# A change to a kernel

A Trainium2 kernel in raw Bass. Each change is traced through the code before it is run; then its result is given, and at the end why.

## The inputs

From the reference program:

~~~python
D_MODEL = 1024
BATCH = 1
SEQ = 256
DEPTH = 1
D_MIX = D_MODEL
LRU_WIDTH = D_MIX // 4
LRU_BLOCKS = 4
LRU_CONV = 4
LRU_C = 8.0
HG_HEADS = 4
HG_DK = 64
HG_DV = 64
HG_CHUNK = 64
ATT_HEADS = 8
ATT_HD = 64
MOBA_BLOCK = 256
MOBA_TOPK = 3
Q_BLOCK = 64
D_FF = 4 * D_MODEL
EPS = 1e-6
NEG = -1e30
TINY = 1e-30
SPLITS = (LRU_WIDTH, LRU_WIDTH,
          HG_HEADS * HG_DK, HG_HEADS * HG_DK, HG_HEADS * HG_DV, HG_HEADS * HG_DV,
          ATT_HEADS * ATT_HD, ATT_HEADS * ATT_HD, ATT_HEADS * ATT_HD)
D_IN = sum(SPLITS)
D_OUT_CAT = LRU_WIDTH + HG_HEADS * HG_DV + ATT_HEADS * ATT_HD
GLA_HEADS = 4
GLA_DK = 128
GLA_DV = 256
GLA_RANK = 16
GLA_TAU = 16.0
GLA_CHUNK = 64
GLA_QK = GLA_HEADS * GLA_DK
GLA_V = GLA_HEADS * GLA_DV
SGU_GROUPS = 8
SGU_CH = D_MODEL // SGU_GROUPS
SGU_W = SGU_GROUPS * SGU_CH
SGU_CHUNK = 128
PEER_HEADS = 8
PEER_NKEYS = 128
PEER_NEXP = PEER_NKEYS * PEER_NKEYS
PEER_DQ = 256
PEER_TOPK = 16
PEER_BLOCK = 128
IN_WIDTH = sum(IN_SIZES)
def setup_inputs(seed=0):
    out = dict(first_inputs(seed))
    for name, value in second_inputs(seed + 1).items():
        if name != "x":
            out[name + "_2"] = value
    return out
def setup_inputs(seed=0):
    import zlib
    import numpy as np
    out = dict(_drawn_inputs(seed))
    spreads = {}
    factors = {'lru_ba': 8.0,
     'lru_bx': 8.0,
     'hg_norm_w': 4.724,
     'lru_out_norm': 2.936,
     'b_ada_2': 4.011,
     'norm1_w_2': 8.0,
     'b_alpha_2': 8.0,
     'gla_norm_w_2': 8.0,
     'sgu_ln_w_2': 8.0,
     'sgu_ln_b_2': 8.0,
     'sgu_b_2': 8.0,
     'norm2_w_2': 8.0,
     'peer_w_q_2': 8.0,
     'peer_keys1_2': 8.0,
     'peer_keys2_2': 8.0,
     'peer_down_2': 8.0,
     'peer_up_2': 8.0,
     'final_norm_w_2': 2.818}
    for name, (base, spread) in spreads.items():
        noise = np.random.default_rng([zlib.crc32(name.encode()), seed]).standard_normal(out[name].shape)
        drawn = base * np.exp(spread * noise) if base else spread * noise
        out[name] = __import__('jax').numpy.asarray(drawn.astype(out[name].dtype))
    for name, factor in factors.items():
        out[name] = (out[name] * factor).astype(out[name].dtype)
    return out
~~~

## The kernel

This version passes the check below. Parts that the changes do not touch are left out, as marked.

~~~python
import concourse.bass as bass
from concourse import mybir
from concourse.alu_op_type import AluOpType as ALU
from contextlib import ExitStack
import numpy as np
F32 = mybir.dt.float32
F32R = mybir.dt.float32r
U32 = mybir.dt.uint32
BF16 = mybir.dt.bfloat16
ACT = mybir.ActivationFunctionType
AX = mybir.AxisListType
P = 128
D = 1024
T = 256
TT = T // P
# ... lines 16 to 19 left out
R = 4
N_IN_F, N_IN_M, N_WOUT, N_FFN, N_IN2_F, N_IN2_M, N_WOUT2, N_WQ, N_PEER = 16, 8, 8, 32, 8, 48, 8, 16, NEXP_ROWS
T_IN_F = 0
T_IN_M = T_IN_F + N_IN_F
T_WOUT = T_IN_M + N_IN_M
T_FFN = T_WOUT + N_WOUT
T_IN2_F = T_FFN + 2 * N_FFN
T_IN2_M = T_IN2_F + N_IN2_F
T_WOUT2 = T_IN2_M + N_IN2_M
T_WQ = T_WOUT2 + N_WOUT2
# ... lines 30 to 40 left out
    before = GROUPS[:GROUPS.index(group)]
    if not before or group == "peer":
        return None
    last = before[-1]
    return ("turned_xg", turn(last[:-2], 4, bank + 1)) if last in TRANSPOSES else (READ_OUT[last], bank + 1)
def acc_filled(group, bank):
    before = GROUPS[:GROUPS.index(group)]
# ... lines 48 to 55 left out
LEVELS = [1, 2, 4, 8, 16, 32, 64]
# ... lines 57 to 76 left out
def build(nc, x, stream, ada, cols, rows, lru_w, hgmask, causal, alibi, iota, walr, wup, sguw, keys, out):
    ctx = ExitStack()
    with ctx:
# ... lines 80 to 82 left out
        def S(name):
            if name not in sems:
                sems[name] = ctx.enter_context(nc.semaphore(name))
            return sems[name]
# ... lines 87 to 128 left out
        zM = take(2048, TT, D)
        y = take(2048, TT, D)
        adar = take(4096, R, 1024)
        lw = take(256, 4, 64)
        c8 = take(2)
        tiny = take(16)
        xc, la, lb_, lc, ld, gy = (take(512, 2, T) for _ in range(6))
        ri = take(1024, 4, T)
        hk, hq, hb, h1, h2 = (take(512, 2, T) for _ in range(5))
        hdec = take(1024, 2, 512)
        hQ = take(1024, 2, 512)
        hK = take(1024, 2, 512)
# ... lines 141 to 147 left out
        sg = xg_[:, 1536:2048].rearrange("p (a b) -> p a b", a=2)
# ... lines 149 to 154 left out
        adar2 = arena[:, top[0] - 4096:top[0]].rearrange("p (r n) -> p r n", r=R)
# ... lines 156 to 193 left out
        bank = [ctx.enter_context(nc.psum_tensor(f"bank{i}", [P, 512], F32)) for i in range(8)]
# ... lines 195 to 208 left out
        def _(sp):
            def tile(slot, row, free):
                if free is not None:
                    sp.wait_ge(lo_done, free)
                sp.dma_start(raw[:, slot, :], stream[bass.ds(row, P), :]).then_inc(raw_full[slot], 16)
# ... lines 214 to 219 left out
            sp.dma_start(lw.rearrange("p a b -> p (a b)"), lru_w).then_inc(S("consts1_in"), 16)
            sp.dma_start(msk.rearrange("p a b -> p (a b)").bitcast(U32), hgmask).then_inc(S("consts1_in"), 16)
            sp.dma_start(tmp, rows[:, 0:D].to_broadcast([P, D])).then_inc(S("consts1_in"), 16)
            sp.dma_start(ali, alibi).then_inc(S("consts1_in"), 16)
            sp.dma_start(gate1, rows[:, 5 * D:6 * D].to_broadcast([P, D])).then_inc(S("gate1_b"), 16)
            for n in range(R):
                sp.dma_start(adar[:, n, :], ada[n * P:(n + 1) * P, :]).then_inc(ada_full[n], 16)
            def ada_loads(a, b):
                with sp.Fori(0, (b - a) // R) as i:
                    for u in range(R):
                        sp.wait_ge(ada_used, i * R + (a - R + u + 1))
                        sp.dma_start(adar[:, u, :], ada[bass.ds(i * (R * P) + (a + u) * P, P), :])\
                            .then_inc(ada_full[u], 16)
# ... lines 233 to 248 stand in the diff
            sp.dma_start(wupt, wup).then_inc(S("consts2_in"), 16)
            sp.dma_start(rw.rearrange("p a b -> p (a b)"), rows[:, 2 * D:4 * D].to_broadcast([P, 2 * D]))\
                .then_inc(S("consts2_in"), 16)
            sp.dma_start(sgw.rearrange("p a b -> p (a b)"), sguw).then_inc(S("consts2_in"), 16)
            sp.dma_start(gla_w, rows[:, D:2 * D].to_broadcast([P, D])).then_inc(S("consts2_in"), 16)
            sp.dma_start(caus, causal).then_inc(S("consts2_in"), 16)
            with sp.Fori(0, (T_IN2_M + 40 - T_IN2_F - 8) // R) as i:
                for u in range(R):
                    tile(u, i * (R * P) + (T_IN2_F + 8 + u) * P, i * R + (T_IN2_F + 8 - R + u + 1))
            sp.wait_ge(S("mod_done"), 1)
            sp.dma_start(gate2, rows[:, 6 * D:7 * D].to_broadcast([P, D])).then_inc(S("gate2_b"), 16)
# ... lines 260 to 276 stand in the diff
            sp.dma_start(g_spill, gate2).then_inc(S("spilled"), 16)
            sp.wait_ge(S("spilled"), 32)
# ... lines 279 to 281 left out
            with sp.Fori(0, (T_UP + HALF - T_WQ) // R) as i:
                for u in range(R):
                    tile(u, i * (R * P) + (T_WQ + 8 + u) * P, i * R + (T_WQ + 8 - R + u + 1))
# ... lines 285 to 288 left out
            sp.dma_start(fin_w, rows[:, 4 * D:5 * D].to_broadcast([P, D])).then_inc(S("last_in"), 16)
            with sp.Fori(0, (T_END - T_UP - HALF - 8) // R) as i:
# ... lines 291 to 297 left out
        def _(pool):
            def lo(slot, count):
                pool.wait_ge(hi_done, count)
                nc.gpsimd.tensor_tensor(wlo[:, slot, :], raw[:, slot, :], whi[:, slot, :].bitcast(F32),
                                        ALU.subtract).then_inc(lo_done, 1)
            def los(a, b):
                with pool.Fori(0, (b - a) // R) as i:
                    for u in range(R):
                        lo((a + u) % R, i * R + (a + u + 1))
# ... lines 307 to 315 left out
            own(nc.gpsimd.memset(hQ[:, :, :].rearrange("p a b -> p (a b)"), 0.0))
            own(nc.gpsimd.memset(hK[:, :, :].rearrange("p a b -> p (a b)"), 0.0))
            own.sync()
            nc.gpsimd.memset(ones, 1.0).then_inc(S("ones_set"), 1)
            own.sync()
# ... lines 321 to 327 stand in the diff
            los(T_WOUT + R, T_FFN + R)
            rstd(S("squares"), squared("mlp"), s_(SS["mlp"]), rs("mlp"), 2, 1.0 / D, S("roots"))
            los(T_FFN + R, T_IN2_F + R)
            rstd(S("squares"), squared("fin"), s_(SS["fin"]), rs("fin"), 2, 1.0 / D, S("roots"))
            rstd(S("squares"), squared("in2"), s_(SS["n1"]), rs("n1"), 2, 1.0 / D, S("roots"))
            los(T_IN2_F + R, T_IN2_M + 16 + R)
            rstd(S("squares"), squared("sgv"), s_(SS["sgv"]), rs("sgv"), 2, 1.0 / D, S("roots"))
            los(T_IN2_M + 16 + R, T_IN2_M + 44 + R)
            rstd(S("gla_ss"), 8, gss, grs, 8, 1.0 / 256, S("roots"))
            los(T_IN2_M + 44 + R, T_WOUT2 + R)
            los(T_WOUT2 + R, T_WQ + R)
            rstd(S("squares"), squared("wq"), s_(SS["n2"]), rs("n2"), 2, 1.0 / D, S("roots"))
            los(T_WQ + R, T_END)
            rstd(S("squares"), squared("last"), s_(SS["last"]), rs("last"), 2, 1.0 / D, S("roots"))
        @block.scalar
        def _(act):
            def hi(slot, group, used):
                act.wait_ge(raw_full[slot], group * 16 + 16)
                if used is not None:
                    act.wait_ge(tile_used, used)
                nc.scalar.activation(whi[:, slot, :], raw[:, slot, :], ACT.Copy).then_inc(hi_done, 1)
            def his(a, b):
                with act.Fori(0, (b - a) // R) as i:
                    for u in range(R):
                        hi((a + u) % R, i + (a + u) // R, i * R + (a + u + 1 - R))
# ... lines 353 to 364 left out
            for n in range(R):
                hi(n, 0, None)
            upper("mix")
            act.wait_ge(S("col_in"), 16)
# ... lines 369 to 382 stand in the diff
            for c in range(2):
                last = nc.scalar.activation(ri[:, 2 + c, :], bank[5][:, c * T:(c + 1) * T], ACT.Sigmoid,
# ... lines 385 to 390 stand in the diff
                nc.scalar.activation(src, src, ACT.Ln, bias=1.0).then_inc(S("hf_ln"), 1)
            def level_dec(l):
                act.wait_ge(S("h_diff"), l + 1)
                if l == 7:
                    nc.scalar.activation(hdec[:, 1, 0:256], hdec[:, 1, 0:256], ACT.Exp, scale=-1.0)
                    nc.scalar.activation(hdec[:, 1, 256:512].rearrange("p (c t) -> p c t", c=2), hb[:, :, P:T],
                                         ACT.Exp).then_inc(S("h_dec"), 1)
                else:
                    d = hdec[:, l % 2, :].rearrange("p (a two h) -> p a two h", two=2, h=LEVELS[l])
                    nc.scalar.activation(d[:, :, 0, :], d[:, :, 0, :], ACT.Exp, scale=-1.0)
                    nc.scalar.activation(d[:, :, 1, :], d[:, :, 1, :], ACT.Exp).then_inc(S("h_dec"), 1)
# ... lines 402 to 411 left out
            for h in range(8):
# ... lines 413 to 415 left out
                if h == 2:
                    act.wait_ge(S("la_done"), 1)
                    nc.scalar.activation(lb_, la, ACT.Exp)
                    nc.scalar.activation(lc, la, ACT.Tanh).then_inc(S("a_done"), 1)
# ... lines 420 to 425 stand in the diff
            act.wait_ge(S("att_y"), 2)
# ... lines 427 to 430 left out
            his(T_WOUT + R, T_FFN + R)
# ... lines 432 to 440 left out
            def units(base, count, func, name):
                def his_of(i, n0):
                    for n in (base + 3 + n0 * 2, base + 4 + n0 * 2):
                        hi(n % R, i + n // R if i is not None else n // R,
                           i * R + (n + 1 - R) if i is not None else n + 1 - R)
                unit(0, base + 1, None, func, name)
                hi((base + 4) % R, (base + 4) // R, base + 1)
                unit(1, base + 2, None, func, name)
                his_of(None, 1)
                with act.Fori(0, (count - 2) // 2) as j:
# ... lines 451 to 454 left out
                hi(n % R, n // R, n + 1 - R)
            units(T_FFN, N_FFN, ACT.Relu, "ffn")
# ... lines 457 to 464 left out
            def read_out(group, tiles_end, dst, func, sum_to=None):
                for b in range(4):
                    if b < 3:
                        act.wait_ge(acc_ready, acc_filled(group, b))
# ... lines 469 to 473 left out
                    last.then_inc(S(READ_OUT[group]), 1)
# ... lines 475 to 497 left out
            nc.scalar.activation(xn, mr, ACT.Sigmoid).then_inc(S("r_sig"), 1)
# ... lines 499 to 563 left out
        def _(pe):
            def f_tile(slot, count, dst, turned=None):
                pe.wait_ge(lo_done, count)
                for k in range(KC):
                    if turned and k % 2 == 0:
                        pe.wait_ge(S("turned_lo"), turn(turned, 4, k // 2 + 1))
# ... lines 570 to 574 left out
            def m_tile(slot, count, ah, al, group=None, start=False, final=False):
                pe.wait_ge(lo_done, count)
                start = start or group is not None
                for b in range(4):
                    tt, half = b // 2, b % 2
                    cs = slice(half * 512, (half + 1) * 512)
                    ts = slice(tt * P, (tt + 1) * P)
                    if group is not None:
                        name, n = acc_freed(group, b)
# ... lines 584 to 587 left out
                    if b == 3:
# ... lines 589 to 596 stand in the diff
            def transposes(group, name, src):
                pe.wait_ge(S("unturned"), turn(name, 2, 2))
                for b in range(4):
                    freed = acc_freed(group, b)
# ... lines 601 to 615 left out
            with pe.Fori(0, N_IN_F // R - 1) as i:
# ... lines 617 to 628 stand in the diff
                    for j in range(2):
                        k = 2 * m + j
                        last = nc.tensor.matmul(bank[6 + g % 2][:, :], sil[:, k:k + 1].to_broadcast([P, P]),
                                                ring[:, n % R, j * 512:(j + 1) * 512],
                                                start=(k == 0), stop=(k == KC - 1))
                    last.then_inc(ada_used, 1)
                ada_at[0] += count
            def a_scores(h):
                ps = slice(64 * (h % 2), 64 * (h % 2) + 64)
                if h:
                    pe.wait_ge(S("a_max"), h)
                q_, k_ = zF[ps, 8 + h // 2, :], zF[ps, 12 + h // 2, :]
                nc.tensor.matmul(bank[3][:, 0:128], q_[:, 0:P], k_[:, 0:P], start=True, stop=True)
                nc.tensor.matmul(bank[3][:, 128:384], q_[:, P:T], k_, start=True, stop=True)\
# ... lines 643 to 651 left out
            def a_values(h):
                pe.wait_ge(S("a_pT"), h + 1)
                v_ = slice(512 + 64 * h, 512 + 64 * h + 64)
                o_ = slice(64 * h, 64 * h + 64)
                nc.tensor.matmul(bank[0][:, o_], pT[:, h % 2, 0:128], zM[:, 0, v_], start=True, stop=True)
                nc.tensor.matmul(bank[1][:, o_], pT[:, h % 2, 128:256], zM[:, 0, v_], start=True, stop=False)
# ... lines 658 to 664 stand in the diff
                    pe.wait_ge(S("h_acc"), 2 * l)
                if l == 8:
                    for c in range(2):
                        for odd in range(2):
                            ps = slice(64 * odd, 64 * odd + 64)
                            cs = slice(c * P, (c + 1) * P)
                            last = nc.tensor.matmul(bank[4 + odd][:, cs], hdec[ps, 1, 0:256][:, cs],
                                                    hdec[ps, 1, 256:512][:, cs], start=True, stop=True)
                            if c:
                                last.then_inc(S("h_sc"), 1)
                    return
                src_k, src_q = (hK[:, (l - 1) % 2, :], hQ[:, (l - 1) % 2, :]) if l else \
                    (hk.rearrange("p a b -> p (a b)"), hq.rearrange("p a b -> p (a b)"))
                for n in range(4):
                    tt, c = n // 2, n % 2
                    for odd in range(2):
                        ps = slice(64 * odd, 64 * odd + 64)
                        cs = slice(c * T + tt * P, c * T + (tt + 1) * P)
                        last = nc.tensor.matmul(bank[4 + odd][:, n * P:(n + 1) * P], src_k[ps, cs],
                                                src_q[ps, cs], start=True, stop=True)
                        if n == 3:
                            last.then_inc(S("h_sc"), 1)
            pe.wait_ge(S("in_m"), 4)
# ... lines 688 to 703 stand in the diff
                    a_scores(l + 1)
# ... lines 705 to 708 left out
                ada_tiles(l % 2)
            pe.wait_ge(S("lru_h"), 1)
            for tt in range(TT):
                for c in range(2):
                    last = nc.tensor.transpose(bank[3][:, tt * T + c * P:tt * T + (c + 1) * P],
                                               xc[:, c, tt * P:(tt + 1) * P], ident[:, :])
            last.then_inc(S("lru_tr"), 1)
            pe.wait_ge(S("h_acc"), 18)
            for tt in range(TT):
                for h in range(4):
                    dst = bank[5][:, tt * T + h * 64:tt * T + (h + 1) * 64]
                    last = nc.tensor.matmul(dst, att[:, 4 * (h % 2) + 2 * tt + h // 2, :], zM[:, tt, h * 64:(h + 1) * 64],
                                            start=True, stop=(tt == 0))
                    if tt:
# ... lines 723 to 729 stand in the diff
            ada_tiles(4)
            transposes("mlp_T", "mlp", xn)
            ada_tiles(4)
            def pairs(base, count, group, name, name_of_turn):
# ... lines 734 to 738 left out
                m_of((base + 2) % R, base + 3, 0, 1, group=group)
                with pe.Fori(0, (count - 2) // 2) as j:
# ... lines 741 to 745 left out
                m_of(n % R, n + 1, (count - 1) % 2, count, final=True)
# ... lines 747 to 758 stand in the diff
                                        stop=(k == KC - 1))
            last.then_inc(S("alr"), 1)
            m_group(T_IN2_M, "m_sv")
# ... lines 762 to 766 left out
            m_group(T_IN2_M + 8, "m_su")
            m_group(T_IN2_M + 16, "m_v")
# ... lines 769 to 776 left out
            m_group(T_IN2_M + 24, "m_r")
# ... lines 778 to 788 left out
            m_group(T_IN2_M + 32, "m_ga")
# ... lines 790 to 799 left out
            m_group(T_IN2_M + 40, "m_gb")
            pe.wait_ge(S("go_done"), 1)
            ada_tiles(4)
            transposes("merged_T", "merged", go)
            ada_tiles(4)
# ... lines 805 to 810 stand in the diff
                pe.wait_ge(S("pq_out"), n - 1)
                f_tile((T_WQ + n) % R, T_WQ + n + 1, bank[4 + n % 2][:, 0:T])
            with pe.Fori(0, N_WQ // R - 1) as i:
                for u in range(R):
                    pe.wait_ge(S("pq_out"), i * R + (R + u - 1))
                    f_tile(u, i * R + (T_WQ + R + u + 1), bank[4 + u % 2][:, 0:T])
# ... lines 817 to 832 left out
            def weights4(q, i):
# ... lines 834 to 836 left out
                for t_ in range(4):
                    for part in range(3):
                        last = nc.tensor.matmul(bank[6 + q % 2][:, t_ * HALF:(t_ + 1) * HALF], oneB[:, q % 2, t_, :],
                                                oneA[:, q % 2, part, t_, :], start=(part == 0), stop=(part == 2))
# ... lines 841 to 873 left out
        def _(v):
            own = Steps(v, S("dve_steps"))
            tst, tsc, ttt, stt = nc.vector.tensor_tensor, nc.vector.tensor_scalar, nc.vector.tensor_tensor, \
# ... lines 877 to 880 left out
            def scaled(name, key):
                v.wait_ge(S("roots"), rooted(name))
                for tt in range(TT):
                    tsc(xn[:, tt, :], xres[:, tt, :], rs(key, tt), None, ALU.mult).then_inc(S("unturned"), 1)
            def turned(group, name, gains, shifts=None):
                def lower_part(b):
                    v.wait_ge(S("turned_hi"), turn(name, 4, b + 1))
                    ttt(xl[:, 2 * b:2 * b + 2, :], xg[:, 2 * b:2 * b + 2, :],
                        xh[:, 2 * b:2 * b + 2, :].bitcast(F32), ALU.subtract).then_inc(S("turned_lo"), 1)
                for b in range(4):
                    v.wait_ge(acc_ready, acc_filled(group, b))
                    for j in range(2):
                        k = 2 * b + j
                        src = bank[b][:, j * T:(j + 1) * T]
                        if gains is None:
                            ins = nc.vector.tensor_copy(xg[:, k, :], src)
                        elif shifts is None:
                            ins = tsc(xg[:, k, :], src, gains[:, k:k + 1], None, ALU.mult)
                        else:
                            ins = tsc(xg[:, k, :], src, gains[:, k:k + 1], shifts[:, k:k + 1], ALU.mult, ALU.add)
                        if j:
                            ins.then_inc(S("turned_xg"), 1)
                    if b:
                        lower_part(b - 1)
                lower_part(3)
            def ada_group(g):
                v.wait_ge(ada_used, 4 * (g + 1))
                if g >= 8:
                    v.wait_ge(S("gate1_b" if g < 10 else "gate2_b"), 16)
                    dst = (gate1 if g < 10 else gate2)[:, (g % 2) * 512:(g % 2 + 1) * 512]
                    ttt(dst, bank[6 + g % 2][:, :], dst, ALU.add).then_inc(S("ada_out"), 1)
                    return
                own.sync()
                diag = gate2[:, 0:512].rearrange("p (a b) -> p a b", a=4)
                ttt(diag, bank[6 + g % 2][:, :].rearrange("p (a b) -> p a b", a=4),
                    ident[:, :].unsqueeze(1).to_broadcast([P, 4, P]), ALU.mult).then_inc(S("ada_out"), 1)
                v.wait_ge(S("ada_out"), g + 1)
                own(nc.vector.tensor_reduce(mod[:, 4 * g:4 * g + 4], diag, AX.X, ALU.add)); own.sync()
                last = ttt(mod[:, 4 * g:4 * g + 4], mod[:, 4 * g:4 * g + 4], c_("bada", 4 * g, 4), ALU.add)
                last.then_inc(S("mod_done"), 1) if g == 7 else own(last)
            def filled(group, b, tiles_end):
                if b < 3:
                    v.wait_ge(acc_ready, acc_filled(group, b))
                else:
                    v.wait_ge(tile_used, tiles_end)
# ... lines 926 to 929 left out
            def chunks(a, n, dst, j0, done, scale=None):
                with v.Fori(0, n // 2) as i:
                    for u in range(2):
                        v.wait_ge(tile_used, i * 2 + (a + u + 1))
                        d_ = dst[:, bass.ds(i * 2 + (j0 + u), 1), :]
                        src = bank[4 + u][:, 0:T].unsqueeze(1)
                        if scale is None:
                            nc.vector.tensor_copy(d_, src).then_inc(done, 1)
                        else:
                            tsc(d_, src, scale, None, ALU.mult).then_inc(done, 1)
            z, s, s2, acc, m = (tiny[:, 2 * j:2 * j + 2] for j in range(5))
            def series(terms):
                for n in terms:
                    own(ttt(acc, acc, s2, ALU.mult)); own.sync()
                    own(tsc(acc, acc, 1.0 / n, None, ALU.add)); own.sync()
            chunks(T_IN_F, 4, zF, 0, S("in_f"))
            v.wait_ge(S("lam_exp"), 1)
            own(tsc(s2, z, 2.0, None, ALU.add)); own.sync()
# ... lines 948 to 957 left out
            own(tsc(m, c_("lam"), -1.0, 0.0, ALU.mult, ALU.max)); own.sync()
            own(stt(acc, acc, 2.0, m, ALU.mult, ALU.add)); own.sync()
# ... lines 960 to 969 stand in the diff
            for j in (2, 1, 0):
                own.sync()
                for c in range(2):
                    last = stt(xc[:, c, 3 - j:T], zF[:, c, 0:T - 3 + j], c_("convw", 4 * c + j),
                               xc[:, c, 3 - j:T], ALU.mult, ALU.add)
                    if j:
                        own(last)
            last.then_inc(S("xc_done"), 1)
            own(ttt(gy, zF[:, 2:4, :], zF[:, 2:4, :], ALU.mult)); own.sync()
            own(tsc(gy, gy, 0.044715, 1.0, ALU.mult, ALU.add)); own.sync()
            ttt(gy, gy, zF[:, 2:4, :], ALU.mult).then_inc(S("gy_arg"), 1)
            f_ = zF[:, 6:8, :]
# ... lines 982 to 995 stand in the diff
            v.wait_ge(S("hk_done"), 1)
            for c in range(2):
# ... lines 998 to 1024 stand in the diff
                    if l:
# ... lines 1026 to 1028 left out
                    mk = msk[:, l:l + 1, :].bitcast(U32).to_broadcast([P, 4, P])
                    if l:
                        nc.vector.copy_predicated(dst, mk, src).then_inc(S("h_acc"), 1)
                    else:
                        ttt(dst, src, ident[:, :].unsqueeze(1).to_broadcast([P, 4, P]), ALU.mult)\
                            .then_inc(S("h_acc"), 1)
            def a_soft(h):
# ... lines 1036 to 1043 left out
                tsc(nmx[:, 2 * h:2 * h + 2], nmx[:, 2 * h:2 * h + 2], -1.0, None, ALU.mult).then_inc(S("a_max"), 1)
            def head_pT(h):
                v.wait_ge(S("a_tr"), h + 1)
# ... lines 1047 to 1079 stand in the diff
                    own(ttt(ld, ri[:, 2:4, :], xc, ALU.mult))
                    stt(lc, la, 1.0, lc, ALU.add, ALU.mult).then_inc(S("lru_m2"), 1)
                if l == 5:
                    v.wait_ge(S("lru_sqrt"), 1)
                    own(ttt(ld, ld, lc, ALU.mult)); own.sync()
                    for c in range(2):
# ... lines 1086 to 1093 stand in the diff
                                      bank[4 + odd][:, 0:T].rearrange("p (a b) -> p a b", a=2))\
                    .then_inc(S("h_acc"), 1)
# ... lines 1096 to 1102 left out
            for tt in range(TT):
                ttt(y[:, tt, 512:1024].rearrange("p (h e) -> p h e", h=8),
# ... lines 1105 to 1110 stand in the diff
            own(ttt(h1, y[:, :, 256:512], y[:, :, 256:512], ALU.mult)); own.sync()
            nc.vector.tensor_reduce(hss, h1.rearrange("p a (h e) -> p (a h) e", h=4), AX.X, ALU.add)\
                .then_inc(S("hg_ss"), 1)
            v.wait_ge(S("roots"), rooted("lru"))
            for tt in range(TT):
                own(tsc(y[:, tt, 0:256], y[:, tt, 0:256], rs("lru", tt), None, ALU.mult))
            v.wait_ge(S("roots"), rooted("hg"))
            v.wait_ge(S("roots"), rooted("att"))
            for tt in range(TT):
                yv = y[:, tt, 256:512].rearrange("p (h e) -> p h e", h=4)
                own(ttt(yv, yv, hrs[:, 4 * tt:4 * tt + 4].unsqueeze(2).to_broadcast([P, 4, 64]), ALU.mult))
            own.sync()
# ... lines 1123 to 1131 stand in the diff
                    xv = xres[:, b // 2, (b % 2) * 512:(b % 2 + 1) * 512]
                    ttt(xv, xv, bank[b][:, :], ALU.add).then_inc(S(done), 1)
# ... lines 1134 to 1141 stand in the diff
                    v.wait_ge(tile_used, used)
                nc.vector.tensor_copy(uh[:, slot, :], ua[:, slot, :]).then_inc(S(name + "_uh"), 1)
                v.wait_ge(S(name + "_uh"), n)
                ttt(ul[:, slot, :], ua[:, slot, :], uh[:, slot, :].bitcast(F32), ALU.subtract)\
                    .then_inc(S(name + "_lo"), 1)
            def hidden(base, count, name, gate):
# ... lines 1148 to 1151 left out
                with v.Fori(0, (count - 2) // 2) as j:
# ... lines 1153 to 1156 left out
            hidden(T_FFN, N_FFN, "ffn", lambda s_, i: ttt(ua[:, s_, :], ua[:, s_, :], ua[:, s_, :], ALU.mult))
            add_to_x("ffn", T_IN2_F, "x2_done")
            v.wait_ge(S("roots"), rooted("fin"))
# ... lines 1160 to 1171 stand in the diff
            with v.Fori(0, 2) as i:
                for u in range(2):
                    v.wait_ge(tile_used, i * 2 + (T_IN2_F + u + 1))
                    tsc(qk[:, bass.ds(i * 2 + u, 1), :], bank[4 + u][:, 0:T].unsqueeze(1), 128 ** -0.5, None,
# ... lines 1176 to 1179 left out
            def read_out(group, tiles_end, dst, done):
                for b in range(4):
                    filled(group, b, tiles_end)
# ... lines 1183 to 1185 left out
            for h in range(4):
                own(tsc(t2[:, h, :], bank[6 + h // 2][:, (h % 2) * T:(h % 2 + 1) * T], c_("balpha", h), None, ALU.add))
# ... lines 1188 to 1192 left out
            tsc(s_(SS["sgm"]), s_(SS["sgm"]), -1.0 / D, None, ALU.mult).then_inc(S("sg_mean"), 1)
            v.wait_ge(S("consts2_in"), 96)
            ttt(sgw, sgw, caus.unsqueeze(1).to_broadcast([P, 8, P]), ALU.mult).then_inc(S("sgw_masked"), 1)
            v.wait_ge(S("roots"), rooted("sgv"))
            v.wait_ge(S("sg_mean"), 1)
            for tt in range(TT):
                own(tsc(msv[:, tt, :], msv[:, tt, :], s_(SS["sgm"])[:, tt:tt + 1], rs("sgv", tt), ALU.add, ALU.mult))
# ... lines 1200 to 1210 left out
            ttt(v8(t1), v8(tG), v8(tG)[:, :, 63:64].to_broadcast([P, 8, P]), ALU.subtract).then_inc(S("g_diff"), 1)
# ... lines 1212 to 1230 left out
            for tt in range(TT):
                v.wait_ge(S("g_sc"), tt + 1)
                ttt(AT[:, 4 * tt:4 * tt + 4, :], bank[4 + tt][:, :].rearrange("p (a b) -> p a b", a=4),
                    caus.unsqueeze(1).to_broadcast([P, 4, P]), ALU.mult).then_inc(S("g_at"), 1)
# ... lines 1235 to 1240 left out
            own(ttt(mr, mr, gla_w.unsqueeze(1).to_broadcast([P, TT, D]), ALU.mult)); own.sync()
# ... lines 1242 to 1252 left out
            for b in range(4):
                tt, cs = b // 2, slice((b % 2) * 512, (b % 2 + 1) * 512)
                v.wait_ge(S("gb_out"), b + 1)
# ... lines 1256 to 1264 stand in the diff
                        gate1[:, (b % 2) * 512:(b % 2 + 1) * 512], ALU.mult))
                own.sync()
                xv = xres[:, b // 2, (b % 2) * 512:(b % 2 + 1) * 512]
# ... lines 1268 to 1273 stand in the diff
                v.wait_ge(S("sc_mm"), q + 1)
                nc.vector.tensor_copy(scs[:, 4 * q:4 * q + 4, :], bank[q % 4][:, :].rearrange("p (a b) -> p a b", a=4))\
# ... lines 1276 to 1296 left out
            own(tsc(i1, i1, 128.0, None, ALU.mult)); own.sync()
            for a1, a2, dst in ((v1, v2, cand), (i1, i2, cidx)):
                for a in range(8):
                    n = 16 // (a + 1)
                    at = PAIRS.index((a, 0))
                    own(ttt(dst[:, :, at:at + n], a1[:, :, a:a + 1].to_broadcast([P, 16, n]), a2[:, :, 0:n], ALU.add))
# ... lines 1303 to 1307 left out
            ttt(tg, tv, tv[:, :, 0:1].to_broadcast([P, 16, 16]), ALU.subtract).then_inc(S("top_shift"), 1)
# ... lines 1309 to 1331 left out
            ttt(tg, tg, trs.unsqueeze(2).to_broadcast([P, 16, 16]), ALU.mult).then_inc(S("chosen"), 1)
# ... lines 1333 to 1343 left out
            def onehots(half, q, i):
# ... lines 1345 to 1355 left out
                ttt(oneA[:, slot], same.unsqueeze(1).to_broadcast([P, 3, 4, HALF]),
                    picks[:, 2:5, ts].unsqueeze(3).to_broadcast([P, 3, 4, HALF]), ALU.mult).then_inc(S("onehot"), 1)
# ... lines 1358 to 1363 left out
            def lower(c, i):
# ... lines 1365 to 1367 left out
                ttt(ul[:, c % 2, :], src, uh[:, c % 2, :].bitcast(F32), ALU.subtract).then_inc(S("u_lo"), 1)
# ... lines 1369 to 1475 left out
~~~

## The check

Each version is built for the chip and then run in the instruction-level simulator with its race detector on. The run must end, and the outputs must be finite and agree with the reference within bounds. A version can fail by a data race, a semaphore race, a deadlock, NaN or inf, wrong values, a read of memory that it has not written, or a refusal by the build. The simulator fills memory that was never written with NaN and refuses most reads of bytes that still belong to an earlier tile.

## Change 1, to the kernel above

~~~diff
--- before.py
+++ after.py
@@ -233,16 +233,16 @@
             with sp.Fori(0, (T_FFN - R) // R) as i:
                 for u in range(R):
                     tile(u, i * (R * P) + (R + u) * P, i * R + (u + 1))
-            ada_loads(R, 24)
+            ada_loads(R, 16)
             for n in range(T_FFN, T_FFN + 8):
                 tile(n % R, n * P, n - R + 1)
-            ada_loads(24, 32)
+            ada_loads(16, 24)
             with sp.Fori(0, (T_IN2_F - T_FFN) // R - 1) as i:
                 for u in range(R):
                     tile(u, i * (R * P) + (T_FFN + 8 + u) * P, i * R + (T_FFN + 8 - R + u + 1))
             for n in range(T_IN2_F + 4, T_IN2_F + 7):
                 tile(n % R, n * P, n - R + 1)
-            ada_loads(32, 36)
+            ada_loads(24, 32)
             tile((T_IN2_F + 7) % R, (T_IN2_F + 7) * P, T_IN2_F + 7 - R + 1)
             sp.wait_ge(S("fin_done"), 2)
             sp.dma_start(wal.rearrange("p a b -> p (a b)"), walr).then_inc(S("consts2_in"), 16)
@@ -260,17 +260,19 @@
             sp.wait_ge(S("g_sc"), 3)
             def ada2_loads(a):
                 for n in range(a, a + R):
-                    if n >= 40:
+                    if n >= 36:
                         sp.wait_ge(ada_used, n - R + 1)
                     sp.dma_start(adar2[:, n % R, :], ada[n * P:(n + 1) * P, :]).then_inc(ada_full[n % R], 16)
-            ada2_loads(36)
+            ada2_loads(32)
             for n in range(T_IN2_M + 40, T_WOUT2 + 7):
                 tile(n % R, n * P, n - R + 1)
+            ada2_loads(36)
+            tile((T_WOUT2 + 7) % R, (T_WOUT2 + 7) * P, T_WOUT2 + 7 - R + 1)
             ada2_loads(40)
-            tile((T_WOUT2 + 7) % R, (T_WOUT2 + 7) * P, T_WOUT2 + 7 - R + 1)
+            for n in range(T_WQ, T_WQ + 7):
+                tile(n % R, n * P, n - R + 1)
             ada2_loads(44)
-            for n in range(T_WQ, T_WQ + 8):
-                tile(n % R, n * P, n - R + 1)
+            tile((T_WQ + 7) % R, (T_WQ + 7) * P, T_WQ + 7 - R + 1)
             sp.wait_ge(S("unturned"), turn("wq", 2, 2))
             sp.dma_start(x_spill, xs[:, :]).then_inc(S("spilled"), 16)
             sp.wait_ge(S("ada_out"), 12)
@@ -321,7 +323,43 @@
             rstd(S("squares"), squared("mix"), s_(SS["mix"]), rs("mix"), 2, 1.0 / D, S("roots"))
             for n in range(R):
                 lo(n, n + 1)
-            los(R, T_WOUT + R)
+            los(R, T_WOUT)
+            kf, qf, bf = (t_.rearrange("p a b -> p (a b)") for t_ in (hk, hq, hb))
+            def level_diff(l):
+                h = LEVELS[l]
+                if l >= 2:
+                    pool.wait_ge(S("h_qk"), l - 1)
+                g_ = bf.rearrange("p (a n) -> p a n", n=2 * h)
+                nc.gpsimd.tensor_tensor(hdec[:, l % 2, :].rearrange("p (a n) -> p a n", n=2 * h), g_,
+                    g_[:, :, h - 1:h].to_broadcast([P, 256 // h, 2 * h]), ALU.subtract).then_inc(S("h_diff"), 1)
+            def level_qk(l):
+                h = LEVELS[l]
+                pool.wait_ge(S("h_dec"), l + 1)
+                if l >= 2:
+                    pool.wait_ge(S("h_sc"), 2 * l)
+                sh = "p (a two h) -> p a two h"
+                d_, k_, q_, K_, Q_ = (t_.rearrange(sh, two=2, h=h) for t_ in
+                                      (hdec[:, l % 2, :], kf, qf, hK[:, l % 2, :], hQ[:, l % 2, :]))
+                nc.gpsimd.tensor_tensor(K_[:, :, 0, :], k_[:, :, 0, :], d_[:, :, 0, :], ALU.mult)
+                nc.gpsimd.tensor_tensor(Q_[:, :, 1, :], q_[:, :, 1, :], d_[:, :, 1, :], ALU.mult).then_inc(S("h_qk"), 1)
+            pool.wait_ge(S("hb_done"), 1)
+            level_diff(0)
+            level_diff(1)
+            for l in range(7):
+                level_qk(l)
+                if l + 2 < 7:
+                    level_diff(l + 2)
+                if l == 5:
+                    pool.wait_ge(S("h_qk"), 6)
+                    nc.gpsimd.tensor_tensor(hdec[:, 1, 0:256].rearrange("p (c t) -> p c t", c=2), hb[:, :, 0:P],
+                                            hb[:, :, P - 1:P].to_broadcast([P, 2, P]), ALU.subtract)\
+                        .then_inc(S("h_diff"), 1)
+            pool.wait_ge(S("h_dec"), 8)
+            x_ = hdec[:, 1, :].rearrange("p (s c t) -> p s c t", s=2, c=2)
+            nc.gpsimd.tensor_tensor(x_[:, 0], x_[:, 0], hk[:, :, 0:P], ALU.mult)
+            nc.gpsimd.tensor_tensor(x_[:, 1], x_[:, 1], hq[:, :, P:T], ALU.mult).then_inc(S("h_qk"), 1)
+            for n in range(T_WOUT, T_WOUT + R):
+                lo(n % R, n + 1)
             rstd(S("squares"), squared("lru"), s_(SS["lru"]), rs("lru"), 2, 1.0 / 256, S("roots"))
             rstd(S("squares"), squared("att"), s_(SS["att"]), rs("att"), 2, 1.0 / 512, S("roots"))
             rstd(S("hg_ss"), 1, hss, hrs, 8, 1.0 / 64, S("roots"))
@@ -369,14 +407,17 @@
             nc.scalar.activation(sil, c_("c"), ACT.Sigmoid).then_inc(S("sil_sig"), 1)
             act.wait_ge(S("lam_abs"), 1)
             nc.scalar.activation(tiny[:, 0:2], tiny[:, 0:2], ACT.Exp, scale=-1.0).then_inc(S("lam_exp"), 1)
-            his(R, T_WOUT + R)
+            def upper_of(a, b):
+                for n in range(a, b):
+                    hi(n % R, n // R, n + 1 - R)
+            his(R, T_IN_M + R)
             act.wait_ge(S("in_f"), 16)
             nc.scalar.activation(hk, zF[:, 6:8, :], ACT.Sigmoid, scale=-1.0).then_inc(S("hk_done"), 1)
             nc.scalar.activation(hq, zF[:, 4:6, :], ACT.Sigmoid).then_inc(S("hq_sig"), 1)
-            act.wait_ge(S("in_m"), 4)
-            nc.scalar.activation(sg, zM[:, :, 256:512], ACT.Sigmoid).then_inc(S("sg_sig"), 1)
+            upper_of(T_IN_M + 4, T_IN_M + 5)
             act.wait_ge(S("gy_arg"), 1)
             nc.scalar.activation(ld, gy, ACT.Sigmoid, scale=2.0 * 0.7978845608028654).then_inc(S("gy_sig"), 1)
+            upper_of(T_IN_M + 5, T_IN_M + 6)
             act.wait_ge(S("lru_gates"), 1)
             for c in range(2):
                 nc.scalar.activation(ri[:, c, :], bank[4][:, c * T:(c + 1) * T], ACT.Sigmoid, bias=c_("ba", c))
@@ -385,6 +426,7 @@
                                             bias=c_("bx", c))
             last.then_inc(S("ri_done"), 1)
             for k, src in enumerate((h1, h2)):
+                upper_of(T_IN_M + 6 + k, T_IN_M + 7 + k)
                 act.wait_ge(S("hf_abs"), k + 1)
                 own(nc.scalar.activation(src, src, ACT.Exp, scale=-1.0))
                 own.sync()
@@ -420,6 +462,9 @@
                 if h == 4:
                     act.wait_ge(S("lru_m2"), 1)
                     nc.scalar.activation(lc, lc, ACT.Sqrt, scale=-1.0).then_inc(S("lru_sqrt"), 1)
+                if h >= 6:
+                    upper_of(T_WOUT + 2 * (h - 6), T_WOUT + 2 * (h - 5))
+            nc.scalar.activation(sg, zM[:, :, 256:512], ACT.Sigmoid).then_inc(S("sg_sig"), 1)
             for tt in range(TT):
                 act.wait_ge(S("lru_y"), 1)
                 sums(y[:, tt, 0:256], tt, 256, xn, s_(SS["lru"]), S("squares"))
@@ -589,8 +634,10 @@
                         last.then_inc(tile_used, 1)
                     elif final:
                         last.then_inc(acc_ready, 1)
-            def m_group(a, group, turned=None):
+            def m_group(a, group, turned=None, fourth=lambda: None):
                 for k in range(KC):
+                    if k == 3:
+                        fourth()
                     if turned and k % 2 == 0:
                         pe.wait_ge(S("turned_lo"), turn(turned, 4, k // 2 + 1))
                     m_tile((a + k) % R, a + k + 1, xh[:, k, :], xl[:, k, :], group if k == 0 else None, final=(k == KC - 1))
@@ -617,12 +664,22 @@
                 for u in range(R):
                     pe.wait_ge(S("in_f"), i * R + (R + u - 1))
                     f_tile(u, i * R + (R + u + 1), bank[4 + u % 2][:, 0:T])
-            m_group(T_IN_M, "in_M")
+            def lru_gates():
+                pe.wait_ge(S("consts1_in"), 64)
+                pe.wait_ge(S("xc_done"), 1)
+                for g in range(2):
+                    for c in range(2):
+                        for b in range(2):
+                            ps = slice(64 * b, 64 * b + 64)
+                            last = nc.tensor.matmul(bank[4 + g][ps, c * T:(c + 1) * T], lw[ps, 2 * g + c, :],
+                                                    xc[ps, c, :], start=True, stop=True)
+                last.then_inc(S("lru_gates"), 1)
+            m_group(T_IN_M, "in_M", fourth=lru_gates)
             ada_at = [0]
             def ada_tiles(count):
                 for n in range(ada_at[0], ada_at[0] + count):
                     g, m = n // 4, n % 4
-                    ring = adar if n < 36 else adar2
+                    ring = adar if n < 32 else adar2
                     pe.wait_ge(ada_full[n % R], 16 * (n // R + 1))
                     if m == 0 and g >= 2:
                         pe.wait_ge(S("ada_out"), g - 1)
@@ -658,7 +715,10 @@
                 nc.tensor.matmul(bank[1][:, o_], pT[:, h % 2, 256:384], zM[:, 1, v_], start=False, stop=True)\
                     .then_inc(S("a_o"), 1)
             def level_scores(l):
-                pe.wait_ge(S("h_qk"), l + 1)
+                if l:
+                    pe.wait_ge(S("h_qk"), l)
+                else:
+                    pe.wait_ge(S("hb_done"), 1)
                 if l == 0:
                     pe.wait_ge(S("ri_done"), 1)
                 else:
@@ -688,16 +748,6 @@
             a_scores(0)
             pe.wait_ge(S("sil_done"), 1)
             ada_tiles(2)
-            pe.wait_ge(S("consts1_in"), 64)
-            pe.wait_ge(S("xc_done"), 1)
-            for g in range(2):
-                for c in range(2):
-                    for b in range(2):
-                        ps = slice(64 * b, 64 * b + 64)
-                        last = nc.tensor.matmul(bank[4 + g][ps, c * T:(c + 1) * T], lw[ps, 2 * g + c, :],
-                                                xc[ps, c, :], start=True, stop=True)
-            last.then_inc(S("lru_gates"), 1)
-            ada_tiles(8)
             for l in range(9):
                 level_scores(l)
                 if l + 1 < 8:
@@ -723,7 +773,7 @@
                         last = nc.tensor.matmul(dst, attx[:, 2 * (h % 2) + h // 2, :], zM[:, 0, h * 64:(h + 1) * 64],
                                                 start=False, stop=True)
             last.then_inc(S("h_o"), 1)
-            ada_tiles(16 - ada_at[0])
+            ada_tiles(8 - ada_at[0])
             transposes("y_T", "y", y)
             ada_tiles(4)
             m_group(T_WOUT, "wout", "y")
@@ -747,12 +797,13 @@
             pairs(T_FFN, N_FFN, "ffn", "ffn", "mlp")
             ada_tiles(8)
             transposes("in2_T", "in2", xn)
+            ada_tiles(4)
             for n in range(2):
                 f_tile((T_IN2_F + n) % R, T_IN2_F + n + 1, bank[4 + n][:, 0:T], None if n else "in2")
             for n in range(2, N_IN2_F):
                 pe.wait_ge(S("qk_out"), n - 1)
                 f_tile((T_IN2_F + n) % R, T_IN2_F + n + 1, bank[4 + n % 2][:, 0:T])
-            pe.wait_ge(S("ada_out"), 9)
+            pe.wait_ge(S("ada_out"), 8)
             pe.wait_ge(S("consts2_in"), 96)
             for k in range(KC):
                 last = nc.tensor.matmul(bank[6][0:16, 0:T], wal[:, k, :], xg[:, k, :], start=(k == 0),
@@ -805,6 +856,7 @@
             m_group(T_WOUT2, "wout2", "merged")
             ada_tiles(4)
             transposes("wq_T", "wq", xn)
+            ada_tiles(4)
             for n in range(2):
                 f_tile((T_WQ + n) % R, T_WQ + n + 1, bank[4 + n][:, 0:T], None if n else "wq")
             for n in range(2, R):
@@ -960,10 +1012,6 @@
             own(tsc(c8, acc, -8.0, None, ALU.mult))
             v.wait_ge(S("sil_sig"), 1)
             ttt(sil, sil, c_("c"), ALU.mult).then_inc(S("sil_done"), 1)
-            for b in range(4):
-                filled("in_M", b, T_WOUT)
-                nc.vector.tensor_copy(zM[:, b // 2, (b % 2) * 512:(b % 2 + 1) * 512], bank[b][:, :])\
-                    .then_inc(S("in_m"), 1)
             v.wait_ge(S("in_f"), 16)
             for c in range(2):
                 own(tsc(xc[:, c, :], zF[:, c, :], c_("convw", 4 * c + 3), c_("convb", c), ALU.mult, ALU.add))
@@ -982,14 +1030,20 @@
             stt(h1, f_, -1.0, f_, ALU.mult, ALU.max).then_inc(S("hf_abs"), 1)
             v.wait_ge(S("hq_sig"), 1)
             own(ttt(hq, hq, zF[:, 4:6, :], ALU.mult))
-            v.wait_ge(S("sg_sig"), 1)
-            own(ttt(sg, sg, zM[:, :, 256:512], ALU.mult))
             v.wait_ge(S("gy_sig"), 1)
             own(ttt(gy, zF[:, 2:4, :], ld, ALU.mult))
             v.wait_ge(S("hf_ln"), 1)
             own(stt(h1, f_, 0.0, h1, ALU.min, ALU.subtract)); own.sync()
             own(tsc(hb, h1, LOG_TINY, None, ALU.subtract)); own.sync()
             stt(h2, hb, -1.0, hb, ALU.mult, ALU.max).then_inc(S("hf_abs"), 1)
+            v.wait_ge(S("ri_done"), 1)
+            for c in range(2):
+                last = tsc(la[:, c, :], ri[:, c, :], c8[:, c:c + 1], None, ALU.mult)
+            last.then_inc(S("la_done"), 1)
+            for b in range(4):
+                filled("in_M", b, T_WOUT)
+                nc.vector.tensor_copy(zM[:, b // 2, (b % 2) * 512:(b % 2 + 1) * 512], bank[b][:, :])\
+                    .then_inc(S("in_m"), 1)
             v.wait_ge(S("hf_ln"), 2)
             own(stt(h1, h1, LOG_TINY, h2, ALU.max, ALU.add)); own.sync()
             v.wait_ge(S("ones_set"), 1)
@@ -998,27 +1052,8 @@
                 for tt in range(TT):
                     ts = slice(tt * P, (tt + 1) * P)
                     last = nc.vector.tensor_tensor_scan(hb[:, c, ts], ones, h1[:, c, ts], 0.0, ALU.mult, ALU.add)
-            last.then_inc(S("h_qk"), 1)
-            v.wait_ge(S("h_qk"), 1)
+            last.then_inc(S("hb_done"), 1)
             v.wait_ge(S("consts1_in"), 64)
-            kf, qf, bf = (t_.rearrange("p a b -> p (a b)") for t_ in (hk, hq, hb))
-            def level_diff(l):
-                h = LEVELS[l]
-                if l >= 2:
-                    v.wait_ge(S("h_qk"), l)
-                g_ = bf.rearrange("p (a n) -> p a n", n=2 * h)
-                ttt(hdec[:, l % 2, :].rearrange("p (a n) -> p a n", n=2 * h), g_,
-                    g_[:, :, h - 1:h].to_broadcast([P, 256 // h, 2 * h]), ALU.subtract).then_inc(S("h_diff"), 1)
-            def level_qk(l):
-                h = LEVELS[l]
-                v.wait_ge(S("h_dec"), l + 1)
-                if l >= 2:
-                    v.wait_ge(S("h_sc"), 2 * l)
-                sh = "p (a two h) -> p a two h"
-                d_, k_, q_, K_, Q_ = (t_.rearrange(sh, two=2, h=h) for t_ in
-                                      (hdec[:, l % 2, :], kf, qf, hK[:, l % 2, :], hQ[:, l % 2, :]))
-                ttt(K_[:, :, 0, :], k_[:, :, 0, :], d_[:, :, 0, :], ALU.mult)
-                ttt(Q_[:, :, 1, :], q_[:, :, 1, :], d_[:, :, 1, :], ALU.mult).then_inc(S("h_qk"), 1)
             def level_acc(l):
                 for odd in range(2):
                     v.wait_ge(S("h_sc"), 2 * l + odd + 1)
@@ -1047,33 +1082,12 @@
                 if h >= 2:
                     v.wait_ge(S("a_o"), h - 1)
                 nc.vector.tensor_copy(pT[:, h % 2, :], bank[2][:, 0:384]).then_inc(S("a_pT"), 1)
-            level_diff(0)
             a_soft(0)
-            level_diff(1)
-            ada_group(0)
             for l in range(8):
-                if l < 7:
-                    level_qk(l)
-                else:
-                    v.wait_ge(S("h_dec"), 8)
-                    x_ = hdec[:, 1, :].rearrange("p (s c t) -> p s c t", s=2, c=2)
-                    ttt(x_[:, 0], x_[:, 0], hk[:, :, 0:P], ALU.mult)
-                    ttt(x_[:, 1], x_[:, 1], hq[:, :, P:T], ALU.mult).then_inc(S("h_qk"), 1)
-                if l + 2 < 7:
-                    level_diff(l + 2)
-                if l == 5:
-                    v.wait_ge(S("h_qk"), 7)
-                    ttt(hdec[:, 1, 0:256].rearrange("p (c t) -> p c t", c=2), hb[:, :, 0:P],
-                        hb[:, :, P - 1:P].to_broadcast([P, 2, P]), ALU.subtract).then_inc(S("h_diff"), 1)
                 level_acc(l)
                 if l + 1 < 8:
                     a_soft(l + 1)
                 head_pT(l)
-                if l == 0:
-                    v.wait_ge(S("ri_done"), 1)
-                    for c in range(2):
-                        last = tsc(la[:, c, :], ri[:, c, :], c8[:, c:c + 1], None, ALU.mult)
-                    last.then_inc(S("la_done"), 1)
                 if l == 3:
                     v.wait_ge(S("a_done"), 1)
                     own(ttt(la, lb_, lb_, ALU.mult)); own.sync()
@@ -1086,8 +1100,8 @@
                         own(nc.vector.tensor_tensor_scan(la[:, c, :], lb_[:, c, :], ld[:, c, :], 0.0, ALU.mult, ALU.add))
                     own.sync()
                     ttt(xc, la, gy, ALU.mult).then_inc(S("lru_h"), 1)
-                if l in (2, 5):
-                    ada_group(1 + l // 5)
+                if l == 4:
+                    ada_group(0)
             for odd in range(2):
                 v.wait_ge(S("h_sc"), 17 + odd)
                 nc.vector.tensor_copy(attx[:, 2 * odd:2 * odd + 2, :],
@@ -1105,6 +1119,8 @@
                     bank[tt][:, :].rearrange("p (h e) -> p h e", h=8),
                     prs.rearrange("p (h t) -> p h t", t=2)[:, :, tt:tt + 1].to_broadcast([P, 8, 64]),
                     ALU.mult).then_inc(S("att_y"), 1)
+            v.wait_ge(S("sg_sig"), 1)
+            own(ttt(sg, sg, zM[:, :, 256:512], ALU.mult))
             v.wait_ge(S("h_o"), 1)
             o_ = bank[5][:, :].rearrange("p (a b) -> p a b", a=2)
             own(nc.vector.tensor_copy(y[:, :, 256:512], o_)); own.sync()
@@ -1123,9 +1139,9 @@
             own(ttt(y[:, :, 256:512], y[:, :, 256:512], sg, ALU.mult)); own.sync()
             for tt in range(TT):
                 tsc(y[:, tt, 512:1024], y[:, tt, 512:1024], rs("att", tt), None, ALU.mult).then_inc(S("unturned"), 1)
-            ada_group(3)
+            ada_group(1)
             turned("y_T", "y", c_("ygain"))
-            ada_group(4)
+            ada_group(2)
             def add_to_x(group, tiles_end, done):
                 for b in range(4):
                     filled(group, b, tiles_end)
@@ -1134,8 +1150,8 @@
             add_to_x("wout", T_FFN, "x1_done")
             scaled("mlp", "mlp")
             turned("mlp_T", "mlp", c_("mlp"))
-            ada_group(5)
-            ada_group(6)
+            ada_group(3)
+            ada_group(4)
             def split_units(slot, name, n, used):
                 v.wait_ge(S(name + "_gated"), n)
                 if used is not None:
@@ -1160,12 +1176,13 @@
             v.wait_ge(S("consts1_in"), 64)
             for tt in range(TT):
                 stt(xres[:, tt, :], xres[:, tt, :], rs("fin", tt), tmp, ALU.mult, ALU.mult).then_inc(S("fin_done"), 1)
+            ada_group(5)
             own(stt(gain[:, 0:8], mod[:, 8:16], 1.0, c_("n1"), ALU.add, ALU.mult))
             own.sync()
             v.wait_ge(S("fin_done"), 2)
             scaled("in2", "n1")
             turned("in2_T", "in2", gain[:, 0:8], mod[:, 0:8])
-            for g in (7, 8):
+            for g in (6, 7):
                 ada_group(g)
             v.wait_ge(S("mod_done"), 1)
             own(stt(gain[:, 8:16], mod[:, 24:32], 1.0, c_("n2"), ALU.add, ALU.mult))
@@ -1256,9 +1273,10 @@
                 own(ttt(msu[:, tt, cs], msu[:, tt, cs], mgb[:, tt, cs], ALU.mult)); own.sync()
                 last = ttt(go[:, tt, cs], go[:, tt, cs], msu[:, tt, cs], ALU.add)
                 last.then_inc(S("unturned"), 1) if b % 2 else own(last)
+            ada_group(8)
+            turned("merged_T", "merged", None)
             ada_group(9)
-            turned("merged_T", "merged", None)
-            ada_group(10)
+            v.wait_ge(S("ada_out"), 10)
             for b in range(4):
                 filled("wout2", b, T_WQ)
                 own(ttt(msv[:, b // 2, (b % 2) * 512:(b % 2 + 1) * 512], bank[b][:, :],
@@ -1268,6 +1286,7 @@
                 ttt(xv, xv, msv[:, b // 2, (b % 2) * 512:(b % 2 + 1) * 512], ALU.add).then_inc(S("x3_done"), 1)
             scaled("wq", "n2")
             turned("wq_T", "wq", gain[:, 8:16], mod[:, 16:24])
+            ada_group(10)
             ada_group(11)
             chunks(T_WQ, 16, pq, 0, S("pq_out"))
             for q in range(8):
~~~

### Trace

1. Hunks in order.
   - SP: the ada load ranges become 4–16, 16–24, 24–32. The `adar2` loads start at 32, and the WOUT2 and WQ tiles are re-interleaved with them.
   - Pool: `los(R, T_WOUT)`, then `level_diff`/`level_qk` over hdec, hK, hQ (semaphores h_diff, h_qk, h_dec, h_sc, hb_done), then `lo` for tiles T_WOUT to T_WOUT+3.
   - ACT: `his(R, T_IN_M + R)`, single `hi` calls spread through the phase, WOUT uppers in the head loop at `h >= 6`, and `sg` moved later.
   - PE: `lru_gates` runs before the fourth M tile (banks 4, 5). `level_scores` counts shift by one. The 8-tile ada burst goes, and `ada_tiles(8 - ada_at[0])` follows the levels.
   - DVE: the `in_M` copies move down, `la` moves up, the level code goes, and ada groups are renumbered by phase.

2. Constants: N_IN_F=16 and N_IN_M=8 give T_IN_M=16, T_WOUT=24, T_FFN=32, R=4.

3. Pool level counts. `level_qk(0)` raises h_qk to 1, and `level_diff(2)` waits for h_qk 1 before overwriting hdec[0]; this matches. The special diff waits for h_qk 6, after `level_qk(5)` has read hdec[1]. Diffs 0–6 and the special one total 8, which is what `level_dec(7)` waits for. h_qk ends at 7+1=8, and `level_scores(8)` waits for 8. `level_qk(l)` waits `h_sc` 2l, meaning `level_scores(l-1)` has read hK[l%2]. The reuse closes.

4. Inputs of the Pool code. hk, hq and hb: are they complete when `hb_done` is 1? DVE waits `hk_done` before the scans and wrote hq earlier in its own queue. The Trainium skill describes the VectorE queue as strict FIFO, and the last scan carries `hb_done`, so Pool and PE see all three. The K_ multiply has no increment, but the same Q7 core handles the same partitions in order, so the Q_ increment covers it. All operands are SBUF, which GPSIMD may access.

5. `lru_gates` before k=3. `xc_done` needs in_f 16 and the convolution, and no longer `in_m`. Banks 4 and 5 were drained by in_f 16. The M tiles use banks 0–3. ACT reaches `hi` of tile 20 on tile_used 17 and tile 21 on tile_used 18, both reached before k=3, so no circle arises there. Tile 23 needs tile_used 20, which comes once the gates have run. The `consts1_in` 64 wait moves with the block.

6. Ada tiles on PE. `ada_tiles(2)` takes n=0,1. In the level loop, `ada_tiles(l % 2)` stands at loop-body indentation: l=1 takes n=2, l=3 takes n=3, l=5 takes n=4, l=7 takes n=5. Tile n waits `ada_full[n % R]` at 16*(n//R+1), so n=4 needs ada_full[0] ≥ 32. Only n=0–3 are loaded up front (`for n in range(R)`). Who loads n=4, and when?

7. SP issues n=4 in `ada_loads(R, 16)`, which follows `sp.Fori(0, (T_FFN - R) // R)`: 7 trips, tiles 4–31. The first trip loads tiles 4–7 with lo_done ≥ 1–4. The middle trip i=3 loads 16–19 with ≥ 13–16. The last, i=6, loads 28–31 with lo_done ≥ 25, 26, 27, 28. SP waits in program order, so n=4 is issued only after lo_done reaches 28.

8. lo_done 25–28 comes from Pool's `for n in range(T_WOUT, T_WOUT + R): lo(n % R, n + 1)`, placed after the whole level sequence. `lo` of tile 26 also needs hi_done 27. In the old code, `los(R, T_WOUT + R)` and `his(R, T_WOUT + R)` stood before the levels, so SP got through without them.

9. Can Pool finish its levels while PE stands at n=4? PE at l=5 has issued `level_scores(5)`, so h_sc is 12, which is what `level_qk(6)` needs. The final x_ multiplies wait only for h_dec 8, and ACT's `level_dec(7)` needs h_diff 8 alone; its position in the ACT stream is in left-out lines. So Pool may reach `lo` of tile 24.

10. hi_done 25 and 26 come from ACT at h=6: `upper_of(24, 26)`. Head 6 needs `a_scores(6)`, issued by PE at l=5 before the ada tile, and `a_soft(6)`, which DVE does in l=5 after `level_acc(5)` on h_sc 12. That can proceed, so lo_done can reach 26 and SP can issue tiles 28 and 29.

11. Tile 30 needs lo_done 27, hence hi of tile 26, which is `upper_of(26, 28)` at the end of ACT's h=7 body. Head 7's exponential stands ahead of it. Its scores come from `a_scores(l + 1)` with l=6, and its negated maximum from `a_soft(7)`, which DVE issues in l=6 after `level_acc(6)`, which waits h_sc 13. That increment is `level_scores(6)`, behind the ada tile at l=5 on PE. The ACT lines holding the head's wait (413–415, or a helper above) are left out, but ACT cannot exponentiate head 7 before its maximum exists.

12. The circle: PE waits at ada n=4 for SP's load. SP waits at tile 30 for lo_done 27. Pool waits for hi_done 27. ACT waits at head 7 for a_max 8. DVE waits for h_sc 13, and that comes from PE. None of these has another source, and no timing changes it, since every wait is in program order on its queue.

13. Could DVE's ada order free it? `ada_group(0)` at l=4 needs ada_used 4, met at l=3. `ada_loads` needs ada_used 1, also met. Neither is the blocked link; the link is SP's weight loop standing ahead of `ada_loads`.

14. Later parts, briefly. `ring = adar if n < 32` agrees with `ada2_loads(32)`. The first `adar2` loads omit the `ada_used` wait because no earlier ada tile sits in that ring, and n ≥ 36 waits `ada_used` n-3. `ada_group(5)` ends at 24 used tiles, matching 4+4+8 after the first 8. These counts agree but are reached only after the circle.

15. Weighing: the level handoff to Pool and the moved gates close. The cycle of step 12 would be met at l=5 on every schedule, resting only on the unseen head-7 wait that the data flow requires. The forecast is a deadlock.

Verdict before the run: it deadlocks (chance of passing: 10 in 100).

### Result

The version deadlocked.

~~~text
DeadlockException: Deadlock detected!
simulate(): machine quiescent with 21 timeline(s) still parked — deadlock:
  core 0 I-1060: parked on SemWait { wait: SyncWait { sync_type: semaphore, id: 161, ant_name: Some("a_max"), wait_mode: sem_ge_imm, wait_value: Some(8), wait_reg: None }, receive_overhead_ns: 4 }
  core 0 I-2528: parked on SemWait { wait: SyncWait { sync_type: semaphore, id: 104, ant_name: Some("ada_full0"), wait_mode: sem_ge_imm, wait_value: Some(32), wait_reg: None }, receive_overhead_ns: 29 }
  core 0 I-5664: parked on SemWait { wait: SyncWait { sync_type: semaphore, id: 143, ant_name: Some("h_sc"), wait_mode: sem_ge_imm, wait_value: Some(13), wait_reg: None }, receive_overhead_ns: 11 }
  core 0 I-699: parked on SemWait { wait: SyncWait { sync_type: semaphore, id: 108, ant_name: Some("hi_done"), wait_mode: sem_ge_imm, wait_value: Some(27), wait_reg: None }, receive_overhead_ns: 35 }
  core 0 I-7067: parked on SemWait { wait: SyncWait { sync_type: semaphore, id: 109, ant_name: Some("lo_done"), wait_mode: sem_ge_reg, wait_value: None, wait_reg: Some("SP_tmp_98") }, receive_overhead_ns: 0 }
[cut]
~~~

## Trying a fix

Step 12 found it: `ada_full0` 32 is PE at ada tile 4, `h_sc` 13 DVE in `level_acc(6)`, `a_max` 8 ACT at head 7, `hi_done` 27 Pool, and SP's register wait likely `lo_done` 27. Only the four preloaded tiles may precede the last level.

~~~diff
--- before.py
+++ after.py
@@ -757,5 +757,5 @@
                 if l < 8:
                     a_turn(l)
-                ada_tiles(l % 2)
+                ada_tiles(l % 2 if l < 4 else 0)
             pe.wait_ge(S("lru_h"), 1)
             for tt in range(TT):
~~~

The level loop now takes only tiles 2 and 3, so PE reaches `level_scores(6)` and `lo_done` can reach 28. `ada_tiles(8 - ada_at[0])` takes tiles 4 to 7 afterwards; `ada_group(0)` still gets `ada_used` 4, and `ada_group(1)` gets 8. Later load, use and `ada_out` counts close when recounted. The remaining risk is a race or a value fault in the moved Pool and ACT work, which the deadlock could have hidden. Chance of passing: 77 in 100.

The patched version passed the check.

The run confirms that with tiles 4 and 5 taken after the levels the circle is gone. The patched version was not run on a chip. It cures the fault and gives up the overlap of those tiles with levels 5 and 7. "Only the four preloaded tiles may precede the last level" is too strict: by the printed waits a tile at l=7 stands behind `level_scores(6)` and `a_scores(7)`. SP's load order is another place to mend.

## Why change 1 failed

The deciding rule is the code's: waits block in each engine's program order, so a load that waits for nothing unusual is still held by every wait queued before it on SP. The old kernel had the same SP order. There `los(R, T_WOUT + R)` and `his(R, T_WOUT + R)` stood before the level work and protected these lines. The same waits would hang a chip (not run).

The trace in hindsight. The forecast was right, by the real cause. Steps 6 to 8 decided it, with the circle closed in steps 11 and 12. Step 14 is false where it says "matching 4+4+8 after the first 8". The printed PE calls after the first 8 are 4, 4, 4 and 8, giving 12, 16, 20 and 28, so the 24 that `ada_group(5)` needs falls inside the batch of 8. Step 11 rested on left-out lines for head 7's wait, and the message confirms it. Step 9 left the place of `level_dec(7)` open; Pool's parked wait shows that its level work had been issued.

To carry over. When conversions of streamed tiles move behind a compute phase, check each load queued after those tiles on the same DMA-issuing engine. If a step of the phase waits for such a load, and a conversion that the load is queued behind cannot run until work after that step is done, the in-order waits close a circle.
